# A change to a kernel

A Trainium2 kernel in raw Bass. Each change is traced through the code before it is run; then its result is given, and at the end why.

## The inputs

From the reference program:

~~~python
D_MODEL = 1024
BATCH = 1
SEQ = 512
DEPTH = 1
D_RWKV = D_MODEL
RWKV_HEAD = 64
RWKV_HEADS = D_RWKV // RWKV_HEAD
LORA_W = 64
LORA_A = 64
LORA_G = 128
DECAY_SCALE = math.exp(-0.5)
GN_EPS = 64e-5
D_CONV = D_MODEL
CONV_WIDTH = 31
N_EXPERTS = 64
TOP_K = 8
N_GROUPS = 8
TOPK_GROUPS = 4
D_EXPERT = 256
D_SHARED = 256
ROUTED_SCALE = 2.5
MOE_BLOCK = 1024
N_BRANCH = 2
LN_EPS = 1e-5
RW_SPLITS = (D_RWKV, D_RWKV, D_RWKV, LORA_W, LORA_W, LORA_A, LORA_A, LORA_G)
RW_COLS = sum(RW_SPLITS)
P_TOTAL = RW_COLS + 2 * D_CONV + N_BRANCH * D_MODEL
kernel_name = "hybrid_rwkv7_conformer_moe_encoder"
_drawn_inputs = setup_inputs
def setup_inputs(seed: int = 0) -> dict:
    key = jax.random.key(seed)
    ks = iter(jax.random.split(key, 48))
    L, D, E, F, Fs = DEPTH, D_MODEL, N_EXPERTS, D_EXPERT, D_SHARED
    beta = (8.0 * DEPTH) ** -0.25
    nrm = lambda shape, s: jax.random.normal(next(ks), shape, jnp.float32) * s
    uni = lambda shape, lo, hi: jax.random.uniform(next(ks), shape, jnp.float32, lo, hi)
    gain = lambda shape: 1.0 + nrm(shape, 0.05)
    return {
        "x": nrm((BATCH, SEQ, D), 1.0),
        "c": nrm((BATCH, D), 1.0),
        "ada_w": nrm((L, D, 6 * D), 0.5 * D ** -0.5),
        "ada_b": nrm((L, 6 * D), 0.02),
        "w_in": nrm((L, D, P_TOTAL), D ** -0.5),
        "shift_mu": uni((L, 2, RW_COLS), 0.0, 0.5),
        "w0": uni((L, 2, D_RWKV), -5.0, 1.0),
        "w_up": nrm((L, 2, LORA_W, D_RWKV), 0.1),
        "a0": nrm((L, 2, D_RWKV), 0.2),
        "a_up": nrm((L, 2, LORA_A, D_RWKV), 0.5 * LORA_A ** -0.5),
        "g_up": nrm((L, LORA_G, D_RWKV), LORA_G ** -0.5),
        "k_k": 0.85 + nrm((L, D_RWKV), 0.05),
        "k_a": gain((L, D_RWKV)),
        "r_k": nrm((L, RWKV_HEADS, RWKV_HEAD), 0.1),
        "lnx_w": gain((L, D_RWKV)),
        "lnx_b": nrm((L, D_RWKV), 0.02),
        "conv_w": nrm((L, CONV_WIDTH, D_CONV), CONV_WIDTH ** -0.5),
        "conv_b": nrm((L, D_CONV), 0.02),
        "cnorm_w": gain((L, D_CONV)),
        "cnorm_b": nrm((L, D_CONV), 0.02),
        "cpw_w": nrm((L, D_CONV, D), beta * D_CONV ** -0.5),
        "cpw_b": nrm((L, D), 0.02),
        "gate_b": nrm((L, N_BRANCH, D), 0.1),
        "w_o": nrm((L, D, D), beta * D ** -0.5),
        "ln1_w": gain((L, D)),
        "ln1_b": nrm((L, D), 0.02),
        "router_w": nrm((L, D, E), D ** -0.5),
        "router_b": nrm((L, E), 0.01),
        "exp_gate": nrm((L, E, D, F), D ** -0.5),
        "exp_up": nrm((L, E, D, F), D ** -0.5),
        "exp_down": nrm((L, E, F, D), beta * F ** -0.5),
        "sh_gate": nrm((L, D, Fs), D ** -0.5),
        "sh_up": nrm((L, D, Fs), D ** -0.5),
        "sh_down": nrm((L, Fs, D), beta * Fs ** -0.5),
        "ln2_w": gain((L, D)),
        "ln2_b": nrm((L, D), 0.02),
    }
def setup_inputs(seed=0):
    import zlib
    import numpy as np
    out = dict(_drawn_inputs(seed))
    spreads = {}
    factors = {'lnx_b': 2.804, 'conv_b': 2.867, 'cnorm_b': 3.016, 'ln2_b': 2.943, 'cnorm_w': 2.823}
    for name, (base, spread) in spreads.items():
        noise = np.random.default_rng([zlib.crc32(name.encode()), seed]).standard_normal(out[name].shape)
        drawn = base * np.exp(spread * noise) if base else spread * noise
        out[name] = __import__('jax').numpy.asarray(drawn.astype(out[name].dtype))
    for name, factor in factors.items():
        out[name] = (out[name] * factor).astype(out[name].dtype)
    return out
~~~

## The kernel

This version passes the check below. Parts that the changes do not touch are left out, as marked.

~~~python
from contextlib import ExitStack
import math
import concourse.bass as bass
from concourse import mybir
F32 = mybir.dt.float32
I32 = mybir.dt.int32
F32R = mybir.dt.float32r
ALU = mybir.AluOpType
ACT = mybir.ActivationFunctionType
AX_X = mybir.AxisListType.X
P = 128
T = 512
# ... lines 13 to 20 left out
def hold(pool, sem, value, held):
    pool.wait_ge(sem, value)
    pool.sem_inc(held, 1)
class Chain:
    def __init__(self, eng, sem, held=None):
        self.eng, self.sem, self.n, self.trip, self.held = eng, sem, 0, 0, held
    def enter(self, trip, length):
        self.trip, self.length, self.start = trip * length, length, self.n
# ... lines 29 to 31 left out
    def mark(self, ins):
        ins.then_inc(self.sem, 1)
        self.n += 1
    def wait(self, but=0):
        if self.held is None:
            self.eng.wait_ge(self.sem, self.trip + self.n - but)
        else:
            hold(self.eng, self.sem, self.trip + self.n, self.held)
    def __call__(self, ins):
        self.mark(ins)
        self.wait()
# ... lines 43 to 56 left out
HD = 64
C = 64
LEVELS = 6
# ... lines 60 to 63 left out
        ch(nc.gpsimd.affine_select(out=ap, in_=ap, compare_op=op, fill=0.0, base=base, pattern=pattern,
                                   channel_multiplier=mult))
# ... lines 66 to 93 left out
def modulation_and_norm(nc, g, x, c, ada_w, ada_b):
    with ExitStack() as ctx:
        s = Scope(nc, ctx, "mod")
        GROUP = 512
# ... lines 98 to 156 left out
        def _(v):
# ... lines 158 to 162 left out
            ch.wait()
# ... lines 164 to 167 left out
            for t in range(TT):
                nc.vector.tensor_scalar(xn[:, t, :], xs[:, t, :], mv[:, t, 0:1], rstd[:, t:t + 1],
                                        ALU.subtract, ALU.mult).then_inc(xn_done, 1)
            v.wait_ge(b_in, 16)
            for n in range(NG):
                v.wait_ge(mod_done, n + 1)
                cs = slice(n * GROUP, (n + 1) * GROUP)
                nc.vector.tensor_tensor(row[:, cs], acc[n][0:1, :], bias[:, cs], ALU.add).then_inc(row_done, 1)
# ... lines 176 to 185 left out
def projections_and_conv(nc, g, ada_w, ada_b, w_in, shift_mu, conv_w, conv_b, cnorm_w, cnorm_b, cpw_w, cpw_b, gate_b):
    with ExitStack() as ctx:
        s = Scope(nc, ctx, "proj")
        NK = len(KINDS)
# ... lines 190 to 201 left out
        aw_in, bias_in, mod_done, mod_read, mod_out = (s.sem(n) for n in "aw_in bias_in mod_done mod_read mod_out".split())
# ... lines 203 to 207 left out
        bank = [s.ps(f"bank{i}") for i in range(NK)]
# ... lines 209 to 212 left out
        held = s.sem("held")
# ... lines 214 to 216 left out
        read = [s.sem(f"read_{k}") for k in KINDS]
# ... lines 218 to 285 left out
        def _(pool):
            def low_part(j, n):
                hold(pool, w_high, n + 1, held)
                nc.gpsimd.tensor_tensor(w_lo[:, j], w[:, j], w_hi[:, j].bitcast(F32), ALU.subtract).then_inc(w_split, 1)
# ... lines 290 to 309 left out
        def _(pe):
# ... lines 311 to 315 left out
            def project(j, trip, free):
# ... lines 317 to 319 left out
                for k in range(KC):
                    if free is None and j == 0:
                        pe.wait_ge(u_split, k + 1)
                    ins = product(bank[j], j, k)
# ... lines 324 to 349 left out
            for n in range(KC):
# ... lines 351 to 355 left out
                for k in range(KC):
                    if n == 0:
                        pe.wait_ge(h_split, k + 1)
                    ins = product(bank[3 + n % 2], 3 + n % 2, k)
                ins.then_inc(cpw_done, 1)
        @block.scalar
        def _(act):
# ... lines 363 to 371 left out
            act.sem_inc(dv, 1)
            for sem in (*stored, mod_out):
                act.sem_inc(sem, 16)
            act.wait_ge(params, 16 * (2 + 6 + KC))
            act.wait_ge(dve, 2)
            def trip(i, ahead):
# ... lines 378 to 386 left out
                nc.scalar.activation(sg[:], bank[1][:], ACT.Sigmoid).then_inc(read[1], 1)
                split_next(1)
                for j in range(3):
                    finished(2 + j)
                    act.wait_ge(stored[j], 16 * (i + 1))
                    nc.scalar.activation(st[:, j], bank[2 + j][:], ACT.Copy, scale=mu[:, 2, bass.ds(j * KC + i, 1)]) \
                      .then_inc(base_done, 1)
                    split_next(2 + j)
                for j in range(2):
                    finished(5 + j)
                    act.wait_ge(stored[3 + j], 16 * (i + 1))
                    nc.scalar.activation(st[:, 3 + j], bank[5 + j][:], ACT.Sigmoid, bias=cols[:, 4 + j, bass.ds(i, 1)]) \
                      .then_inc(gated[j], 1)
                    act.wait_ge(gated[j], i + 1)
                    nc.scalar.sem_inc(read[5 + j], 1)
# ... lines 402 to 405 left out
            for j in range(3):
                act.wait_ge(tile_done, KC * NK + j + 1)
                act.wait_ge(stored[j], 16 * (KC + 1))
                nc.scalar.activation(st[:, j], bank[j][:], ACT.Copy, scale=mu[:, 2, 3 * KC + j:3 * KC + j + 1]) \
# ... lines 410 to 433 left out
        def _(v):
            v.sem_inc(h_used, 1)
            v.sem_inc(mod_read, 1)
            for k in range(KC):
                v.wait_ge(u_high, k + 1)
                nc.vector.tensor_tensor(u_lo[:, k], g["u1T"][:, k], u_hi[:, k].bitcast(F32), ALU.subtract).then_inc(u_split, 1)
# ... lines 440 to 447 left out
            def shift(j, tile, b, done, n_base):
                v.wait_ge(base_done, n_base)
                ch(nc.vector.scalar_tensor_tensor(st[:, j, 1:T], bank[b][:, 0:T - 1], mu[:, 0, tile], st[:, j, 1:T],
                                                  ALU.mult, ALU.add))
                nc.vector.scalar_tensor_tensor(st[:, j, 0:T - 1], bank[b][:, 1:T], mu[:, 1, tile], st[:, j, 0:T - 1],
                                               ALU.mult, ALU.add).then_inc(shifted[j], 1)
                v.wait_ge(shifted[j], done)
                v.sem_inc(read[b], 1)
            with v.Fori(0, KC) as i:
                ch.enter(i, 2 * CW - 1 + 3)
# ... lines 458 to 460 left out
                nc.vector.tensor_tensor(hp[:, PAD:PAD + T], bank[0][:], sg[:], ALU.mult).then_inc(dv, 1)
                v.wait_ge(dv, i + 2)
                v.sem_inc(read[0], 1)
                o = hc[:, bass.ds(i, 1), :].rearrange("p a t -> p (a t)")
                for j in range(CW):
                    for h in range(2):
                        half = slice(h * T // 2, (h + 1) * T // 2)
# ... lines 468 to 471 left out
                        else:
                            ch.wait(1)
                            ins = nc.vector.scalar_tensor_tensor(o[:, half], src, cwT[:, bass.ds(i, 1), j], o[:, half],
                                                                 ALU.mult, ALU.add)
                        if j < CW - 1 or h == 0:
                            ch.mark(ins)
                ins.then_inc(h_used, 1)
                ch.wait()
# ... lines 480 to 486 left out
            for j in range(3):
                shift(j, slice(3 * KC + j, 3 * KC + j + 1), j, KC + 1, 3 * KC + j + 1)
            v.wait_ge(mean_done, 1)
            for k in range(KC):
                nc.vector.tensor_tensor(hc[:, k], hc[:, k], pstat[:], ALU.subtract).then_inc(cent, 1)
# ... lines 492 to 497 left out
            def conv_low(n):
                v.wait_ge(c_high, n + 1)
                nc.vector.tensor_tensor(w_lo[:, 3 + n % 2], w[:, 3 + n % 2], w_hi[:, 3 + n % 2].bitcast(F32), ALU.subtract) \
# ... lines 501 to 503 left out
            for k in range(KC):
                v.wait_ge(h_high, k + 1)
                nc.vector.tensor_tensor(u_lo[:, k], hc[:, k], u_hi[:, k].bitcast(F32), ALU.subtract).then_inc(h_split, 1)
            for n in range(KC):
# ... lines 508 to 511 left out
                nc.vector.scalar_tensor_tensor(yo[:, n % 2], bank[3 + n % 2][:], cols[:, 3, n:n + 1], gb[:, n % 2],
                                               ALU.add, ALU.mult).then_inc(cpw_read, 1)
                v.wait_ge(cpw_read, n + 1)
                v.sem_inc(yb_done, 1)
# ... lines 516 to 531 left out
NCH = T // C
# ... lines 533 to 535 left out
NU = 4
# ... lines 537 to 566 left out
def job_steps(p, d, first, last):
    fill = lambda at: fill_steps(d, p, at, first, last)
    steps = [(("T", d, X, 0), p) for X in range(2)] + fill("A0")
    for j in range(1, LEVELS):
        steps += [(("U", d, X, j), p) for X in range(2)] + [(("V", d, X, j), p) for X in range(2)]
        steps += fill(f"B{j}")
        if j < LEVELS - 1:
# ... lines 574 to 617 left out
def rwkv(nc, g, w0, w_up, a0, a_up, g_up, k_k, k_a, r_k, lnx_w, lnx_b):
    uses = BankUses()
    with ExitStack() as ctx:
# ... lines 621 to 637 left out
        QR = [s.sb(f"QR{d}", [P, NCH, 2, C]) for d in range(2)]
# ... lines 639 to 642 left out
        RBs = [s.sb(f"RB{d}", [P, NCH, 3, P]) for d in range(2)]
# ... lines 644 to 648 left out
        Tn, Tt, U = (s.sb(n, [P, NCH, P]) for n in ("Tn", "Tt", "U"))
        Sb = s.sb("Sb", [P, 2, P])
        yt = s.sb("yt", [P, T])
        fin = s.sb("fin", [P, 2, T])
        mlow, mup, mg, sum64, mean64, cmask = (g[n] for n in MASKS)
        sq2 = s.sb("sq2", [P, T])
        fsqb = s.sb("fsqb", [P, T])
        bank = [s.ps(f"bank{i}") for i in range(8)]
        full = [s.sem(f"full{i}") for i in range(8)]
        free = [s.sem(f"free{i}") for i in range(8)]
# ... lines 659 to 665 stand in the diff
            a = ap.unsqueeze(1)
            return a.broadcast_to([P, n] + list(ap.shape[1:]))
        def wait_full(eng, step, pair):
            b, n = uses(step, pair)
            eng.wait_ge(full[b], n + 1)
            return bank[b]
        def now_read(ins, step, pair):
# ... lines 673 to 676 left out
        def _(sp):
# ... lines 678 to 684 left out
            def load_pair(i):
# ... lines 686 to 688 left out
                for d in range(2):
                    rows = slice(d * HD, (d + 1) * HD)
# ... lines 691 to 700 left out
            def trip(i):
                sp.wait_ge(S["in_used"], i + 1)
                sp.wait_ge(S["bon_done"], i + 1)
                sp.wait_ge(S["wst_used"], i + 1)
                load_pair(i + 1)
                sp.wait_ge(S["fin_done"], i + 2)
# ... lines 707 to 710 left out
        def _(pool):
            ch = Chain(pool, S["pchain"], S["held"])
            pool.sem_inc(S["job_done"], 1)
            def prep(i, d, q, first=False, zeroed=None):
                v3 = lambda ap: ap.rearrange("p (n c) -> p n c", c=C)
                hold(pool, S["th"], q + 1, S["held"])
                if d == 1:
                    ch(nc.gpsimd.tensor_tensor(sq[:], inb[:, 0], kd[:, 0], ALU.mult))
                    ch(nc.gpsimd.tensor_scalar(sq[:], sq[:], pc[:, 7:8], None, ALU.mult))
                    pool.sem_inc(S["rkk"], 1)
                if not first:
                    hold(pool, S["exps"], q, S["held"])
                    hold(pool, S["scanned"], q, S["held"])
                nc.gpsimd.tensor_scalar(lw[:], tw[:], -DS / 2, -DS / 2, ALU.mult, ALU.add).then_inc(S["logw"], 1)
                ch.mark(nc.gpsimd.tensor_scalar(kd[:, d], ta[:], pc[:, 5:6], pc[:, 6:7], ALU.mult, ALU.add))
                ch(nc.gpsimd.tensor_scalar(bb[:], ta[:], 0.5, 0.5, ALU.mult, ALU.add))
                ch.mark(nc.gpsimd.tensor_tensor(kd[:, d], kd[:, d], inb[:, 1], ALU.mult))
                hold(pool, S["scanned"], q + 1, S["held"])
                nc.gpsimd.tensor_tensor(Es[:], Ls[:], lw[:], ALU.subtract).then_inc(S["edone"], 1)
                if d == 0:
                    hold(pool, S["kk_rn"], 4 * (i + 1), S["held"])
                    ch(nc.gpsimd.tensor_tensor(kk[:], kk[:], nrm[:], ALU.mult))
                ch(nc.gpsimd.tensor_tensor(bb[:], bb[:], kk[:], ALU.mult))
                if not first:
                    hold(pool, S["job_done"], q, S["held"])
                hold(pool, S["exps"], q + 1, S["held"])
                if zeroed is not None:
                    pool.wait_ge(S["zeroed"], zeroed)
                ch.mark(nc.gpsimd.tensor_tensor(QR[d][:, :, 0], v3(kk[:]), v3(eE[:]), ALU.mult))
                ch.mark(nc.gpsimd.tensor_tensor(QR[d][:, :, 1], v3(inb[:, 0]), v3((eL if d == 0 else eE)[:]), ALU.mult))
                ch.wait()
                for h in range(2):
                    rows, cs = slice(h * HD, (h + 1) * HD), slice(h * C, (h + 1) * C)
                    for dst, a, b in ((Qb[d][rows, :, cs], kk, eE), (KB[d][rows, :, 0, cs], None, eN),
                                      (KB[d][rows, :, 1, cs], bb, eN)):
                        src = kd[rows, d] if a is None else a[rows]
                        ch.mark(nc.gpsimd.tensor_tensor(dst, v3(src), v3(b[rows]), ALU.mult))
                    if d == 0:
                        ch.mark(nc.gpsimd.tensor_copy(Vbd[rows, :, cs], v3(inb[rows, 2])))
                ch.wait()
                pool.sem_inc(S["bd_ready"], 1)
                if d == 1:
                    pool.sem_inc(S["in_used"], 1)
                    hold(pool, S["bo_copied"], i + 1, S["held"])
                    ch(nc.gpsimd.tensor_tensor(bon[:], bon[:], inb[:, 2], ALU.mult))
                    pool.sem_inc(S["bon_done"], 1)
            prep(0, 0, 0, first=True, zeroed=4)
            prep(0, 1, 1, zeroed=5)
            with pool.Fori(0, PAIRS - 1) as i:
                ch.enter(i, 30)
# ... lines 761 to 763 left out
        @block.tensor
        def _(pe):
            def begin(step, pair):
                b, n = uses(step, pair)
                pe.wait_ge(free[b], n + 1)
                return bank[b]
            def end(ins, step, pair):
# ... lines 771 to 776 stand in the diff
                end(mm(begin((which, d), p)[:], wst[:, d, w], lo[:, w]), (which, d), p)
            def norm_kk(p):
                pe.wait_ge(S["kk_sq"], p.n + 1)
                end(mm(begin(("SS", 0), p)[:], sum64[:], sq2[:]), ("SS", 0), p)
            def mean(p):
                pe.wait_ge(S["job_done"], 2 * p.n + 3)
                end(mm(begin(("MEAN",), p)[:], mean64[:], yt[:]), ("MEAN",), p)
            def variance(p):
                pe.wait_ge(S["fsq"], p.n + 1)
                end(mm(begin(("VAR",), p)[:], mean64[:], fsqb[:]), ("VAR",), p)
            def bonus_and_gate(p):
                pe.wait_ge(S["rkk"], p.n + 1)
                end(mm(begin(("BO", 1), p)[:], sum64[:], sq[:]), ("BO", 1), p)
                pe.wait_ge(S["gst_ready"], 16 * (p.n + 1))
                end(mm(begin(("G", 1), p)[:], gst[:], lo[:, 2]), ("G", 1), p)
                b, n = uses(("G", 1), p)
                pe.wait_ge(full[b], n + 1)
                pe.sem_inc(S["wst_used"], 1)
            def gram(step, p):
                which, d, X = step
                o = begin(step, p)
                for u in range(NU):
                    c = NU * X + u
                    ins = mm(o[:, u * P:(u + 1) * P], KB[d][:, c, 1 if which == "GB" else 0],
# ... lines 801 to 810 left out
            def values(step, p):
# ... lines 812 to 815 left out
                for u in range(NU):
                    c = NU * X + u
                    ins = mm(o[:, u * P:(u + 1) * P], MKs[d][:, c, 0], Vtm[:, c])
                end(ins, step, p)
            def fill(at, p, d, first, last):
                for step, q in fill_steps(d, p, at, first, last):
                    if step[0] in ("ZW", "ZA"):
                        low_rank(q, step[1], step[0])
                    elif step[0] in ("TQ", "TK", "TB", "TV"):
                        turn(step, q)
                    elif step[0] == "MV":
                        values(step, q)
                    else:
# ... lines 829 to 834 stand in the diff
            low_rank(zero, 0, "ZW")
            low_rank(zero, 0, "ZA")
            pe.wait_ge(S["bd_ready"], 1)
            for step, p in gram_steps(0, zero):
                gram(step, p)
            def job(p, d, first=False, last=False):
                J = 2 * p.n + d
                RB, MK = RBs[d], MKs[d]
                for j in range(LEVELS):
                    if j > 0:
# ... lines 845 to 860 stand in the diff
                    if j < LEVELS - 1:
                        for X in range(2):
                            pe.wait_ge(S["tt_ready"], 12 * J + 2 * j + X + 1)
                            o = begin(("T", d, X, j), p)
                            for u in range(NU):
                                ins = nc.tensor.transpose(o[:, u * P:(u + 1) * P], Tt[:, NU * X + u], g["ident"][:])
# ... lines 867 to 870 left out
                for X, n in groups(d):
                    pe.wait_ge(S["w_ready"], 2 * J + X + 1)
                    pe.wait_ge(S["tt_ready"], 12 * J + 2 * (LEVELS - 1) + X + 1)
                    o = begin(("AC", d, X, n), p)
                    for m in range(2):
                        c = NU * X + 2 * n + m
                        ins = mm(o[:, m * 256:(m + 1) * 256], Tt[:, c], W[:, c].rearrange("p a t -> p (a t)"))
                    end(ins, ("AC", d, X, n), p)
                for k, (X, n) in enumerate(groups(d)):
                    pe.wait_ge(S["ac_ready"], 4 * J + k + 1)
                    o = begin(("PR", d, X, n), p)
                    for m in range(2):
                        c = NU * X + 2 * n + m
                        ins = mm(o[:, m * 256:(m + 1) * 256], AC[:, c, 0], RB[:, c, 1:3].rearrange("p a t -> p (a t)"))
                    end(ins, ("PR", d, X, n), p)
                grams = [] if last else gram_steps(1 - d, p if d == 0 else p.next())
                for n, c in enumerate(order(d)):
# ... lines 888 to 891 left out
                    if n < NCH - 1:
                        os_ = begin(("S", d, n), p)[:, 0:P]
                        mm(os_, Kt[:, c], Vtm[:, c], True, False)
                        ins = mm(os_, RB[:, c, 1], AC[:, c, 1], False, n == 0)
                        if n == 0:
                            end(ins, ("S", d, n), p)
                    mm(y, Vtm[:, c], MK[:, c, 1], True, False)
                    ins = mm(y, AC[:, c, 1], RB[:, c, 2], False, n == 0)
# ... lines 900 to 903 left out
                    if n > 0:
                        pe.wait_ge(S["s_ready"], 7 * J + n)
                        pe.wait_ge(S["pr_ready"], 4 * J + n // 2 + 1)
                        if n < NCH - 1:
                            end(mm(os_, PR[:, c, 0], Sb[:, n % 2], False, True), ("S", d, n), p)
                        ins = mm(y, Sb[:, n % 2], PR[:, c, 1], False, True)
# ... lines 910 to 920 left out
        def _(act):
            ch = Chain(act, S["achain"])
            act.sem_inc(S["fin_done"], 1)
# ... lines 924 to 931 left out
            def signal(step, p, sem):
                b, n = uses(step, p)
                act.wait_ge(free[b], n + 2)
                act.sem_inc(S[sem], 1)
            def squares(p):
                act.wait_ge(S["in_ready"], 48 * (p.n + 1))
                act.wait_ge(S["pc_ready"], p.n + 1)
                ch.mark(nc.scalar.activation(kk[:], inb[:, 1], ACT.Copy, scale=pc[:, 4:5]))
                nc.scalar.activation(sq2[:], inb[:, 1], ACT.Square, scale=pc[:, 4:5]).then_inc(S["kk_sq"], 1)
            def norm_root(p):
                o = wait_full(act, ("SS", 0), p)
                now_read(nc.scalar.activation(nrm[:], o[:], ACT.Sqrt), ("SS", 0), p)
                ch.wait()
# ... lines 945 to 952 left out
            def exps(d, q, part):
                if part == 0:
                    act.wait_ge(S["edone"], q + 1)
                    ch.mark(nc.scalar.activation(eE[:], Es[:], ACT.Exp))
                    ch.mark(nc.scalar.activation(eN[:], Ls[:], ACT.Exp, scale=-1.0))
                    return
                if d == 0:
                    ch.mark(nc.scalar.activation(eL[:], Ls[:], ACT.Exp))
                v = Ls[:].rearrange("p (n c) -> p n c", c=C)
                end_ = C - 1 if d == 0 else 0
                ch(nc.scalar.activation(GC[:, d], v[:, :, end_], ACT.Exp))
                act.sem_inc(S["exps"], 1)
# ... lines 965 to 980 left out
            def deviation(p):
                o = wait_full(act, ("VAR",), p)
                now_read(nc.scalar.activation(fsqb[:], o[:], ACT.Sqrt, bias=g["eps"][:, 1:2]), ("VAR",), p)
                signal(("VAR",), p, "fstd")
            def affine(p):
                act.wait_ge(S["fnorm"], p.n + 1)
                one = bass.ds(p.n, 1)
                nc.scalar.activation(yt[:], yt[:], ACT.Identity, scale=lnx[:, 0, one], bias=lnx[:, 1, one]) \
                  .then_inc(S["faff"], 1)
            def job(p, d, first=False, last=False):
                for j in range(LEVELS - 1):
                    if j > 0:
                        turned(f"B{j}", p, d)
                    for X in range(2):
                        copied(("T", d, X, j), p, four(Tn, X))
# ... lines 996 to 1019 left out
                for X, n in groups(d):
                    cs = slice(NU * X + 2 * n, NU * X + 2 * n + 2)
                    o = wait_full(act, ("AC", d, X, n), p)
                    now_read(nc.scalar.activation(AC[:, cs].rearrange("p u a t -> p u (a t)"),
                                                  o[:].rearrange("p (u a) -> p u a", u=2), ACT.Copy), ("AC", d, X, n), p)
                    signal(("AC", d, X, n), p, "ac_ready")
                if d == 0:
                    act.wait_ge(S["fin_done"], p.n + 1)
# ... lines 1028 to 1039 left out
            with act.Fori(0, PAIRS - 1) as i:
                ch.enter(i, 8)
                job(Pair(i, 0), 1)
                job(Pair(i, 1), 0)
                ch.leave(PAIRS - 1)
            last = Pair(None, PAIRS - 1)
            job(last, 1, last=True)
            square_centred(last)
            deviation(last)
            affine(last)
# ... lines 1050 to 1055 stand in the diff
            ch(nc.vector.tensor_scalar(par[:, :, 5], par[:, :, 5], 0.5, None, ALU.mult))
            ch(nc.vector.tensor_scalar(par[:, :, 6], par[:, :, 5], -1.0, 1.0, ALU.mult, ALU.add))
            def signal(step, p, sem):
                b, n = uses(step, p)
                v.wait_ge(free[b], n + 2)
                v.sem_inc(S[sem], 1)
            def pick(p):
# ... lines 1063 to 1066 left out
            def kk_inverse(quarter):
                cs = slice(quarter * P, (quarter + 1) * P)
                nc.vector.reciprocal(nrm[:, cs], nrm[:, cs]).then_inc(S["kk_rn"], 1)
            def scan(d, q, first=False):
# ... lines 1071 to 1073 left out
                r = slice(None) if d == 0 else slice(None, None, -1)
                nc.vector.tensor_tensor_scan(Ls[:, r], cmask[:], lw[:, r], 0.0, ALU.mult, ALU.add).then_inc(S["scanned"], 1)
            def gram_read(step, p):
                which, d, X = step
                cs = slice(NU * X, NU * X + NU)
                o4 = wait_full(v, step, p)[:].rearrange("p (u a t) -> p u a t", u=NU, a=2)
                dst = RBs[d][:, cs, 0:3:2] if which == "GB" else MKs[d][:, cs]
                for h in range(2):
                    rows, fs = slice(h * HD, (h + 1) * HD), slice(h * C, (h + 1) * C)
                    ins = nc.vector.tensor_tensor(dst[rows, :, :, fs], o4[rows],
                                                  mg[rows, d, :, fs].unsqueeze(1).broadcast_to([HD, NU, 2, C]), ALU.mult)
                    if h == 0:
                        ch.mark(ins)
                now_read(ins, step, p)
                if which == "GK":
                    ch.wait()
                    signal(step, p, "mk_ready")
            def inverse_start(p, d):
# ... lines 1092 to 1094 left out
                ch.wait()
                for X in range(2):
                    cs = slice(NU * X, NU * X + NU)
                    ch.mark(nc.vector.tensor_tensor(Tt[:, cs], RBs[d][:, cs, 0], rep(m1t[:, 0], NU), ALU.mult))
                ch.wait()
                for X in range(2):
                    cs = slice(NU * X, NU * X + NU)
                    nc.vector.tensor_tensor(Tt[:, cs], rep(g["ident"][:], NU), Tt[:, cs], ALU.subtract) \
                      .then_inc(S["tt_ready"], 1)
            def centre(p):
                o = wait_full(v, ("MEAN",), p)
                now_read(nc.vector.tensor_tensor(yt[:], yt[:], o[:], ALU.subtract), ("MEAN",), p)
                signal(("MEAN",), p, "cent")
            def inverse_deviation(p, quarter):
                v.wait_ge(S["fstd"], p.n + 1)
                cs = slice(quarter * P, (quarter + 1) * P)
                ch.mark(nc.vector.reciprocal(fsqb[:, cs], fsqb[:, cs]))
            def normalize(p):
                ch.wait()
                nc.vector.tensor_tensor(yt[:], yt[:], fsqb[:], ALU.mult).then_inc(S["fnorm"], 1)
            def merge(p):
                v.wait_ge(S["faff"], p.n + 1)
# ... lines 1117 to 1121 left out
                nc.vector.tensor_tensor(g["u1T"][:, bass.ds(p.n, 1), :].rearrange("p a t -> p (a t)"), yt[:], fin[:, 1],
                                        ALU.add).then_inc(S["fin_done"], 1)
                v.wait_ge(S["fin_done"], p.n + 2)
# ... lines 1125 to 1133 left out
            for t in (Qb[1][:], KB[1][:], *(RB[:, :, 0:3:2] for RB in RBs), *(MK[:] for MK in MKs), PR[:, :, 1]):
                ch.mark(nc.vector.memset(t, 0.0))
            ch.wait()
            v.sem_inc(S["zeroed"], 1)
# ... lines 1138 to 1141 left out
            def job(p, d, first=False, last=False):
# ... lines 1143 to 1146 left out
                for j in range(1, LEVELS):
                    for X in range(2):
                        cs = slice(NU * X, NU * X + NU)
                        o = wait_full(v, ("U", d, X, j), p)
                        ins = nc.vector.tensor_tensor(U[:, cs], o[:].rearrange("p (u t) -> p u t", u=NU),
                                                      rep(mj[:, j], NU), ALU.mult)
                        now_read(ins, ("U", d, X, j), p)
                        signal(("U", d, X, j), p, "u_ready")
                    if j in (3, 4) and d == 1 and not last:
                        kk_inverse(1 if j == 3 else 3)
                    if j == 1 and d == 0 and not first:
                        centre(p.before())
                    if j in (3, 4) and d == 0 and not first:
                        inverse_deviation(p.before(), 0 if j == 3 else 2)
# ... lines 1161 to 1169 stand in the diff
                    if j in (3, 4) and d == 0 and not first:
                        inverse_deviation(p.before(), 1 if j == 3 else 3)
                        if j == 4:
                            normalize(p.before())
                    if j == 2 and d == 1 and not last:
                        kk_scale(p.next())
                        kk_inverse(0)
# ... lines 1177 to 1181 left out
                for X, n in groups(d):
                    cs = slice(NU * X + 2 * n, NU * X + 2 * n + 2)
                    o = wait_full(v, ("PR", d, X, n), p)
                    o4 = o[:].rearrange("p (u a t) -> p u a t", u=2, a=2)
                    ch.mark(nc.vector.tensor_tensor(PR[:, cs, 0], rep(g["ident"][:], 2), o4[:, :, 0], ALU.subtract))
                    for h in range(2):
                        rows, fs = slice(h * HD, (h + 1) * HD), slice(h * C, (h + 1) * C)
                        ins = nc.vector.tensor_tensor(PR[rows, cs, 1, fs], QR[d][rows, cs, 1], o4[rows, :, 1, fs], ALU.subtract)
                        if h == 0:
                            ch.mark(ins)
                    now_read(ins, ("PR", d, X, n), p)
                    ch.wait()
                    signal(("PR", d, X, n), p, "pr_ready")
                grams = [] if last else gram_steps(1 - d, p if d == 0 else p.next())
                for n in range(NCH):
# ... lines 1197 to 1205 left out
                    o4 = o[:].rearrange("p (u a) -> p u a", u=NU)
                    cs = order(d)[NU * half:NU * half + NU]
                    for h in range(2):
                        rows, fs = slice(h * HD, (h + 1) * HD), slice(h * C, (h + 1) * C)
                        y3 = yt[rows].rearrange("p (n c) -> p n c", c=C)
                        y3 = y3[:, cs[0]:cs[-1] + 1] if d == 0 else y3[:, cs[-1]:cs[0] + 1][:, ::-1]
                        src = o4[rows, :, fs]
                        ins = (nc.vector.tensor_copy(y3, src) if d == 0 else
                               nc.vector.tensor_tensor(y3, y3, src, ALU.add))
                        if h == 0:
                            ch.mark(ins)
                    now_read(ins, ("Y", d, half), p)
                    b, m = uses(("Y", d, half), p)
                    v.wait_ge(free[b], m + 2)
                ch.wait()
# ... lines 1221 to 1227 stand in the diff
            last = Pair(None, PAIRS - 1)
            job(last, 1, last=True)
            centre(last)
            for quarter in range(4):
                inverse_deviation(last, quarter)
            normalize(last)
            merge(last)
E = 64
F_EXP = 256
# ... lines 1237 to 1251 left out
def mix_and_route(nc, g, x, w_o, ln1_w, ln1_b, router_w, router_b, sh_gate, sh_up, sh_down):
    with ExitStack() as ctx:
# ... lines 1254 to 1269 left out
        hs = s.sb("hs", [P, 2, T])
# ... lines 1271 to 1282 left out
        before = s.sb("before", [P, P])
# ... lines 1284 to 1290 left out
        bank = [s.ps(f"bank{i}") for i in range(8)]
        (u2_normed, scaled, x_in, rows_in, sh_in, mixed, mix_read, var1, std1, u2_ready, tp_done, tp_read, u2_out, z_ready, z_out,
# ... lines 1293 to 1296 left out
         pos_done pos_read cnt_done nb_ready ci_done m_ready eb_done x1_out pc acc_sem row1""").split())
# ... lines 1298 to 1353 left out
        def _(pe):
            for t in range(TT):
                for k in range(KC):
                    if t == 0:
                        pe.wait_ge(wo_in[k], 16)
                    for h in range(2):
                        ins = nc.tensor.matmul(bank[2 * t + h][:], g["u1T"][:, k, t * P:(t + 1) * P],
# ... lines 1361 to 1363 left out
            for t in range(TT):
                pe.wait_ge(u2_ready, t + 1)
                for h in range(2):
# ... lines 1367 to 1369 left out
                    for k in range(4):
                        ins = nc.tensor.transpose(bank[n % 2][:, k * P:(k + 1) * P], xs[:, t, (4 * h + k) * P:(4 * h + k + 1) * P],
# ... lines 1372 to 1375 left out
            for t in range(TT):
                for k in range(KC):
                    ins = nc.tensor.matmul(bank[2][:, t * E:(t + 1) * E], u2T[:, k, t * P:(t + 1) * P], rw[:, k],
# ... lines 1379 to 1381 left out
            for f in range(2):
                for w in range(2):
                    for k in range(KC):
                        ins = nc.tensor.matmul(bank[4 + 2 * f + w][:], shw[:, k, w, f * P:(f + 1) * P], u2T[:, k],
# ... lines 1386 to 1388 left out
            for t in range(TT):
                for h in range(2):
# ... lines 1391 to 1393 left out
                    for f in range(2):
                        ins = nc.tensor.matmul(bank[n % 2][:], hT[:, f, t * P:(t + 1) * P], shd[:, f, h * 512:(h + 1) * 512],
# ... lines 1396 to 1399 left out
            for t in range(TT):
                o = bank[3][:, t * E:(t + 1) * E]
# ... lines 1402 to 1404 left out
            for t in range(TT):
                ins = nc.tensor.matmul(bank[2][0:E, 0:1], A[:, t], ones[:, 0:1], start=(t == 0), stop=(t == TT - 1))
            ins.then_inc(cnt_done, 1)
            pe.wait_ge(nb_ready, 1)
            nc.tensor.matmul(bank[4][0:E, 0:1], upto[0:E, 0:E], nb[:], start=True, stop=True).then_inc(ci_done, 1)
            pe.wait_ge(m_ready, 1)
            nc.tensor.matmul(bank[5][:, 0:NBT], ones[0:E], M[:], start=True, stop=True)
            nc.tensor.matmul(bank[6][:, 0:NBT], nbr[:], M[:], start=True, stop=True)
            nc.tensor.matmul(bank[7][:, 0:1], nbr[:], ones[0:E, 0:1], start=True, stop=True).then_inc(eb_done, 1)
        @block.scalar
        def _(act):
# ... lines 1416 to 1418 left out
            for t in range(TT):
                act.wait_ge(logit, TT)
                nc.scalar.activation(sc[:, t], bank[2][:, t * E:(t + 1) * E], ACT.Sigmoid).then_inc(score, 1)
            for f in range(2):
                act.wait_ge(h_done, 2 * f + 1)
                nc.scalar.activation(hs[:, f], bank[4 + 2 * f][:], ACT.Silu).then_inc(sh_silu, 1)
            for n in range(2 * TT):
                act.wait_ge(y_done, n + 1)
                nc.scalar.activation(yo[:, n // 2, (n % 2) * 512:(n % 2 + 1) * 512], bank[n % 2][:], ACT.Copy) \
                   .then_inc(y_read, 1)
        @block.vector
        def _(v):
            ch = Chain(v, dve)
            v.wait_ge(rows_in, 80)
            ch.mark(nc.vector.tensor_scalar(rows[:, 0], rows[:, 0], 1.0, None, ALU.add))
            ch(nc.vector.tensor_scalar(rows[:, 3], rows[:, 3], 1.0, None, ALU.add))
            v.wait_ge(x_in, 16)
            def norm(src, dst, n):
                for h in range(2):
                    ch.mark(nc.vector.bn_stats(st[:, h], src[:, h * 512:(h + 1) * 512]))
                ch.wait()
# ... lines 1440 to 1442 left out
                return nc.vector.tensor_scalar(dst, src, mv[:, 0:1], rstd[:, n:n + 1], ALU.subtract, ALU.mult)
            for t in range(TT):
                v.wait_ge(mixed, t + 1)
                for h in range(2):
                    hs_ = slice(h * 512, (h + 1) * 512)
                    nc.vector.tensor_tensor(tmp[:, hs_], bank[2 * t + h][:], rows[:, 0, hs_], ALU.mult).then_inc(mix_read, 1)
# ... lines 1449 to 1456 left out
            for n in range(2 * TT):
                t, h = n // 2, n % 2
                v.wait_ge(tp_done, n + 1)
                nc.vector.tensor_copy(u2T[:, 4 * h:4 * h + 4, t * P:(t + 1) * P],
                                      bank[n % 2][:].rearrange("p (k t) -> p k t", k=4)).then_inc(tp_read, 1)
            v.wait_ge(rt_in, 32)
            v.wait_ge(consts, N_CONSTS)
            for t in range(TT):
                v.wait_ge(score, t + 1)
                ch(nc.vector.tensor_tensor(sel[:, t], sc[:, t], rb[:], ALU.add))
                for q in range(GROUPS):
                    ch.mark(nc.vector.max(m8[:, t, q], sel[:, t, q * PER_GROUP:(q + 1) * PER_GROUP]))
                ch.wait()
# ... lines 1470 to 1479 left out
                v.sem_inc(a_ready, 1)
# ... lines 1481 to 1484 left out
                if t < 2:
                    v.wait_ge(h_done, 2 * t + 2)
                    v.wait_ge(sh_silu, t + 1)
                    nc.vector.tensor_tensor(hT[:, t], hs[:, t], bank[5 + 2 * t][:], ALU.mult).then_inc(up_read, 1)
            for t in range(TT):
                v.wait_ge(pos_done, TT)
                nc.vector.scalar_tensor_tensor(g["pg"][:, :, t, 0], bank[3][:, t * E:(t + 1) * E], 1.0, A[:, t],
                                               ALU.add, ALU.mult).then_inc(pos_read, 1)
            v.wait_ge(cnt_done, 1)
            for j in range(4):
                ch.mark(nc.vector.tensor_scalar(cnt[:, j:j + 1], bank[2][0:E, 0:1], float(P * j), None, ALU.is_gt))
            ch.wait()
            ch(nc.vector.tensor_reduce(nb[:], cnt[:], AX_X, ALU.add))
            v.sem_inc(nb_ready, 1)
            v.wait_ge(ci_done, 1)
            ch(nc.vector.tensor_copy(ci[:], bank[4][0:E, 0:1]))
            ch.mark(nc.vector.tensor_scalar(M[:], iob[:], ci[:], None, ALU.is_ge))
            ch(nc.vector.tensor_scalar(nbr[:], ones[0:E], nb[:], None, ALU.mult))
            v.sem_inc(m_ready, 1)
            v.wait_ge(eb_done, 1)
            ch.mark(nc.vector.tensor_scalar(g["table"][0:1, 0:NBT], bank[5][0:1, 0:NBT], float(E - 1), None, ALU.min))
            ch.mark(nc.vector.tensor_copy(g["table"][0:1, NBT:NBT + 1], bank[7][0:1, 0:1]))
            ch(nc.vector.tensor_copy(g["c0"][:], bank[6][:, 0:NBT]))
            ch(nc.vector.tensor_tensor(g["c0"][:], g["place"][:, 0, 0:NBT], g["c0"][:], ALU.subtract))
            ch(nc.vector.tensor_scalar(g["c0"][:], g["c0"][:], float(P), -float(P), ALU.mult, ALU.add))
def moe(nc, g, exp_gate, exp_up, exp_down, ln2_w, ln2_b):
    with ExitStack() as ctx:
# ... lines 1512 to 1516 left out
        S_ = s.sb("S", [P, TT, P])
        pos = s.sb("pos", [P, TT])
        hs, hm = s.sb("hs", [P, F_EXP]), s.sb("hm", [P, F_EXP])
# ... lines 1520 to 1538 left out
        (s_built, i_done, i_ready, x_zero, x_turned, x_read, silu_done, hm_done, h_turned, h_read,
         y0_read, y1_read, dch, held) = (s.sem(n) for n in (
             "s_built i_done i_ready x_zero x_turned x_read silu_done hm_done h_turned h_read "
             "y0_read y1_read dch held").split())
# ... lines 1543 to 1573 left out
        def _(pool):
            def gather(b, q):
                hold(pool, i_ready, b + 1, held)
# ... lines 1577 to 1584 left out
            def body(b, p, i):
                hold(pool, x_turned, 2 * b + 2, held)
                gather(b + AHEAD, (p + AHEAD) % SLOTS)
                hold(pool, y0_read, b + 2, held)
                hold(pool, y1_read, b + 2, held)
# ... lines 1590 to 1592 left out
                hold(pool, added, 16 * (b + 1), held)
                pool.sem_inc(y_free[p], 1)
# ... lines 1595 to 1598 left out
        def _(pe):
# ... lines 1600 to 1612 left out
            for sem in (*h_done, *d_done, *y_free, y0_read, y1_read):
                pe.sem_inc(sem, 1)
# ... lines 1615 to 1644 left out
        def _(act):
# ... lines 1646 to 1651 left out
            def body(b, p, i):
                act.wait_ge(h_done[p], i + 2)
                nc.scalar.activation(hs[:], pH[:, 0:F_EXP], ACT.Silu).then_inc(silu_done, 1)
# ... lines 1655 to 1664 left out
        def _(v):
# ... lines 1666 to 1673 left out
            def rows(b, q):
# ... lines 1675 to 1681 left out
                ch.wait()
# ... lines 1683 to 1686 left out
            def body(b, p, i):
# ... lines 1688 to 1691 left out
                nc.vector.tensor_tensor(hm[:], hs[:], pH[:, F_EXP:2 * F_EXP], ALU.mult).then_inc(hm_done, 1)
# ... lines 1693 to 1701 left out
def last_norm(nc, g, out):
    with ExitStack() as ctx:
# ... lines 1704 to 1730 left out
        def _(v):
            ch = Chain(v, dve)
            for t in range(TT):
# ... lines 1734 to 1738 left out
                ch.wait()
# ... lines 1740 to 1807 left out
~~~

## The check

Each version is built for the chip and then run in the instruction-level simulator with its race detector on. The run must end, and the outputs must be finite and agree with the reference within bounds. A version can fail by a data race, a semaphore race, a deadlock, NaN or inf, wrong values, a read of memory that it has not written, or a refusal by the build. The simulator fills memory that was never written with NaN and refuses most reads of bytes that still belong to an earlier tile.

## Change 1, to the kernel above

~~~diff
--- before.py
+++ after.py
@@ -659,7 +659,7 @@
         names = """zeroed params lora_in lora_ready in_ready pc_ready wst_ready gst_ready fin_ready kk_sq kk_norm kk_rn
             kk_done in_used logw scanned edone th ta_done exps bd_ready rb_ready mk_ready tt_ready t_ready u_ready
             tm_ready v_ready w_ready ac_ready pr_ready s_ready job_done rkk bo_copied g_copied bon_done cent fsq
-            fstd frs fnorm faff fin_done vchain pchain achain wst_used held""".split()
+            fstd frs fnorm faff fin_done vchain pchain achain wst_used held tiled cleared""".split()
         S = {n: s.sem(n) for n in names}
         block = ctx.enter_context(nc.Block())
         def rep(ap, n):
@@ -771,6 +771,11 @@
                 ins.then_inc(full[uses(step, pair)[0]], 1)
             def mm(out, lhsT, rhs, start=True, stop=True):
                 return nc.tensor.matmul(out, lhsT, rhs, start=start, stop=stop)
+            def by_head(o, u, lhsT, rhs):
+                for h in range(2):
+                    hs = slice(h * HD, (h + 1) * HD)
+                    ins = mm(o[hs, u * P + h * C:u * P + (h + 1) * C], lhsT[hs, hs], rhs[hs, hs])
+                return ins
             def low_rank(p, d, which):
                 pe.wait_ge(S["wst_ready"], 64 * (p.n + 1))
                 w = 0 if which == "ZW" else 1
@@ -829,6 +834,7 @@
                         {"SS": norm_kk, "MEAN": mean, "VAR": variance}[step[0]](q)
             for sem in free:
                 pe.sem_inc(sem, 1)
+            pe.wait_ge(S["cleared"], len(bank))
             pe.wait_ge(S["lora_ready"], 2)
             zero = Pair(None, 0)
             norm_kk(zero)
@@ -845,16 +851,18 @@
                         for X in range(2):
                             pe.wait_ge(S["t_ready"], 10 * J + 2 * (j - 1) + X + 1)
                             o = begin(("U", d, X, j), p)
+                            pe.sem_inc(S["tiled"], 1)
                             for u in range(NU):
                                 c = NU * X + u
-                                ins = mm(o[:, u * P:(u + 1) * P], RB[:, c, 0], Tn[:, c])
+                                ins = by_head(o, u, RB[:, c, 0], Tn[:, c])
                             end(ins, ("U", d, X, j), p)
                         for X in range(2):
                             pe.wait_ge(S["u_ready"], 10 * J + 2 * (j - 1) + X + 1)
                             o = begin(("V", d, X, j), p)
+                            pe.sem_inc(S["tiled"], 1)
                             for u in range(NU):
                                 c = NU * X + u
-                                ins = mm(o[:, u * P:(u + 1) * P], U[:, c], Tt[:, c])
+                                ins = by_head(o, u, U[:, c], Tt[:, c])
                             end(ins, ("V", d, X, j), p)
                     if j > 0:
                         fill(f"B{j}", p, d, first, last)
@@ -1050,6 +1058,8 @@
         @block.vector
         def _(v):
             ch = Chain(v, S["vchain"])
+            for b in bank:
+                nc.vector.memset(b[:], 0.0).then_inc(S["cleared"], 1)
             nc.vector.memset(wst[:], 0.0).then_inc(S["zeroed"], 1)
             v.wait_ge(S["params"], 160)
             ch(nc.vector.tensor_scalar(par[:, :, 0:4], par[:, :, 0:4], 0.5, None, ALU.mult))
@@ -1161,9 +1171,14 @@
                     for X in range(2):
                         cs = slice(NU * X, NU * X + NU)
                         o = wait_full(v, ("V", d, X, j), p)
-                        ins = nc.vector.tensor_tensor(Tt[:, cs], Tt[:, cs], o[:].rearrange("p (u t) -> p u t", u=NU),
-                                                      ALU.subtract)
+                        o4 = o[:].rearrange("p (u t) -> p u t", u=NU)
+                        for h in range(2):
+                            hs = slice(h * HD, (h + 1) * HD)
+                            ins = nc.vector.tensor_tensor(Tt[hs, cs, hs], Tt[hs, cs, hs], o4[hs, :, hs], ALU.subtract)
+                            if h == 0:
+                                ch.mark(ins)
                         now_read(ins, ("V", d, X, j), p)
+                        ch.wait()
                         signal(("V", d, X, j), p, "tt_ready")
                     if j == 1 and d == 0:
                         scan(1, 2 * p.n + 1)
@@ -1221,7 +1236,7 @@
                 v.sem_inc(S["job_done"], 1)
             job(zero, 0, first=True)
             with v.Fori(0, PAIRS - 1) as i:
-                ch.enter(i, 40)
+                ch.enter(i, 40 + 4 * (LEVELS - 1))
                 job(Pair(i, 0), 1)
                 job(Pair(i, 1), 0)
                 ch.leave(PAIRS - 1)
~~~

### Trace

1. The hunks in order.
- Hunk 1 adds semaphores `tiled` and `cleared`.
- Hunk 2 adds `by_head`: two 64×64 matmuls per chunk, on partitions 0:64 and 64:128 of `lhsT`, `rhs` and the PSUM output.
- Hunk 3 makes PE wait for `cleared >= 8`.
- Hunk 4 replaces the full U and V matmuls with `by_head` and adds `pe.sem_inc(S["tiled"], 1)` after each `begin`.
- Hunk 5 adds eight VectorE memsets of `bank[0..7]`, each raising `cleared`.
- Hunk 6 splits the V update of `Tt` into two per-head subtracts, with one `ch.mark` and one `ch.wait()`.
- Hunk 7 raises the vector chain's trip length from 40 to 60.

2. Chain count. Each V read adds one mark (`if h == 0: ch.mark(ins)`). A job has j = 1..5 and X = 0,1, so 10 marks; a trip has two jobs, so 20. The constant is 40 + 4·5 = 60. The first job runs before `ch.enter` with `trip` 0, so its 10 marks sit in `n`. On trip 0 a wait asks for `n`, on trip 1 for 60 + `n`, on trip i for 60·i + `n`. The counts agree.

3. `cleared` and the memsets. VectorE writes fp32 zeros into PSUM, a 4-byte write that is legal for it. PE executes `pe.wait_ge(S["cleared"], len(bank))` before `norm_kk(zero)`, its first matmul. All eight increments come from VectorE, and the wait asks for the final value 8. ScalarE and VectorE reads of a bank follow `full[b]`, which follows PE's wait. The memsets need nothing from PE, so no cycle forms. The `free` increments come before the new wait and are unchanged.

4. `tiled`. It rises 4 per level, 20 per job, two jobs per pair. `PAIRS` is left out; with 16 heads in pairs it would be 8, giving 320. No printed line waits on it, so no wait can be met wrongly. It is a sequencer instruction on PE. The Trainium skill, "PSUM — Partial Sum Buffer", states that such an increment waits only for dispatch, not completion, so it orders no matmul against another. The Trainium skill does not say what range a semaphore holds.

5. Shapes in `by_head`. For u = 0, h = 0: out `o[0:64, 0:64]`, `lhsT[0:64, 0:64]`, `rhs[0:64, 0:64]`. For u = 0, h = 1: out `o[64:128, 64:128]`, operands `[64:128, 64:128]`. For u = 3, h = 1: out `o[64:128, 448:512]`. Both operands start on the same partition, 0 or 64, and the output starts on 0 or 64. These are legal tile positions (0,0) and (64,64). K = 64, M = 64, N = 64, within one bank. Every matmul has `start=True, stop=True`, so cleared written-bits affect no accumulation.

6. Values, U. `RB[:, c, 0]` is zeroed by `memset` over `RB[:, :, 0:3:2]` and `gram_read` writes only `dst[rows, :, :, fs]`, so it is block-diagonal. `Tt` starts as `ident − RB·m1t`, block-diagonal given finite `m1t`, and `Tn` is its transpose. The diagonal blocks of the product equal the per-head products. The off-diagonal blocks of the U bank are no longer written, yet the unchanged line reads the whole bank: `U[:, cs] = o * rep(mj[:, j], NU)`. Those bytes hold zeros from the memset or finite results of earlier steps on that bank, so memory never written is not read; this is what hunk 5 closes. The off-diagonal of `U` may now be garbage, but the V matmul reads only `U[hs, hs]`. No other printed line reads `U`. Should the simulator treat bytes with cleared written-bits as unread-able, a fault would appear here; the PSUM page says such bytes keep old data, readable by VectorE.

7. Values and order, V. The subtracts touch only `Tt[hs, cs, hs]` and `o4[hs, :, hs]`, exactly the bytes `by_head` wrote. The off-diagonal of `Tt` keeps the zeros of `inverse_start`, which the AC matmul needs. Both SBUF and PSUM operands start on the same partition. The h = 0 write is covered by `ch.wait()`, the h = 1 write by `signal` waiting on `free[b] >= n + 2`; `tt_ready` follows both. The bank is released by the h = 1 instruction alone; the h = 0 read precedes it on VectorE's FIFO queue, and `gram_read` uses this form too. PE's next `begin` on that bank could formally precede h = 0's completion only if VectorE finished out of order; this is a small residual risk.

8. Row tiles in one bank. In each U or V step PE issues eight matmuls back to back into one bank, alternating row tile 0 (partitions 0:64 of the operands) and row tile 64. No wait separates h = 0 from h = 1; the only completion increment is `end` on the last. Do they conflict? The same skill page quotes the tiling guide: different column tiles may share a bank on disjoint partitions, but different row tiles may not access one bank at the same time, and software must synchronise them. Tiles (0,0) and (64,64) differ in row tile as well as column tile. The Trainium skill, "TensorE: Matmul & The Clock Gate", states that matmuls on distinct row groups run concurrently, starting a few nanoseconds apart, so queue order does not separate them.

9. The counter-argument. The measured collision is for row tiles writing one bank × quadrant. Here h = 0 writes quadrants 0–1 and h = 1 writes quadrants 2–3, with disjoint columns. Consecutive writes to one quadrant (u = 0, h = 0 and u = 1, h = 0) come from the same row tile and are ordered by the queue. A check per bank × quadrant therefore finds no pair. A second neighbour: the full 128-row matmuls of fills and transposes against the 64-row ones go to other banks or pass through `begin`, which waits on a reader of the previous use. So the only open pair is h = 0 against h = 1, in different quadrants. The added `tiled` increment after `begin` sits exactly at the switch into tiled matmuls and is consistent with a version already adjusted around that boundary.

10. Weighing. Counts, values and initialisation close in steps 2 to 7. The riskiest new access is the pair of row-tile writes into one bank. The vendor's wording is per bank and would make it a conflict at the first U step (j = 1, X = 0 of the first job) on every schedule; the measured rule is per quadrant, and `o[hs, ...]` puts the two tiles in disjoint quadrants, which closes it under that rule. The measured rule is the better supported one. The forecast is a narrow pass, with a PSUM bank conflict as the main alternative.

Verdict before the run: it passes the check (chance of passing: 55 in 100).

### Result

The version passed the check. It also gave the right result on a Trainium2 chip.

## Why change 1 passed

A near version read memory that it had not written, or went out of bounds:

~~~text
RuntimeError: Attempt to read data for psum tensor rwkv_bank7 (id: 24) accessed memory that's potentially conflicting with
  - proj_pstat (line 53, 
~~~

From that version to this one:

~~~diff
--- before.py
+++ after.py
@@ -660,5 +660,5 @@
             kk_done in_used logw scanned edone th ta_done exps bd_ready rb_ready mk_ready tt_ready t_ready u_ready
             tm_ready v_ready w_ready ac_ready pr_ready s_ready job_done rkk bo_copied g_copied bon_done cent fsq
-            fstd frs fnorm faff fin_done vchain pchain achain wst_used held tiled""".split()
+            fstd frs fnorm faff fin_done vchain pchain achain wst_used held tiled cleared""".split()
         S = {n: s.sem(n) for n in names}
         block = ctx.enter_context(nc.Block())
@@ -835,4 +835,5 @@
             for sem in free:
                 pe.sem_inc(sem, 1)
+            pe.wait_ge(S["cleared"], len(bank))
             pe.wait_ge(S["lora_ready"], 2)
             zero = Pair(None, 0)
@@ -1058,4 +1059,6 @@
         def _(v):
             ch = Chain(v, S["vchain"])
+            for b in bank:
+                nc.vector.memset(b[:], 0.0).then_inc(S["cleared"], 1)
             nc.vector.memset(wst[:], 0.0).then_inc(S["zeroed"], 1)
             v.wait_ge(S["params"], 160)
~~~

`by_head` writes only the diagonal blocks `o[hs, u * P + h * C:u * P + (h + 1) * C]`, half of the bank. The unchanged U read still takes the whole bank: `nc.vector.tensor_tensor(U[:, cs], o[:].rearrange(...), rep(mj[:, j], NU), ALU.mult)`. Before the change the full matmuls `o[:, u * P:(u + 1) * P]` wrote all 512 columns on 128 partitions, which protected that read.

The rule comes from the check: the simulator refuses most reads of bytes that still belong to an earlier tile. The near version lacked the memsets and read `rwkv_bank7` while bytes still belonged to `proj_pstat`. The message, as far as it is printed, names no reading instruction. The reader is likely this U read, since the V read takes only `o4[hs, :, hs]`.

`nc.vector.memset(b[:], 0.0).then_inc(S["cleared"], 1)` writes every bank under its new name. `pe.wait_ge(S["cleared"], len(bank))` holds PE's first matmul until all eight have completed. The V matmul reads only `U[hs, hs]`, so stale off-diagonal values never reach it.

The two row tiles in one bank write partitions 0:64 and 64:128. The Trainium skill, "PSUM — Partial Sum Buffer", quotes the vendor's ban per bank but measures collisions per bank × quadrant. The race detector reported nothing, and the chip run gave the right result.

The trace in hindsight. Step 6 decided it: it named the whole-bank U read of blocks that `by_head` skips and credited the memsets. The near version's message, which names only the bank and the earlier tile, fits that, and adding the memsets and the wait removed the fault. Step 2's count holds: 5 × 2 × 2 = 20, 40 + 20 = 60. Steps 8 to 10 ranked the row-tile pair as the main risk; the result settles it for this layout, in the checker and in the chip run. Step 6's doubt about reading bytes with cleared written-bits and step 7's doubt about the h = 0 read raised no fault. Step 4 guessed `PAIRS` = 8, step 6 assumed `Tn` is the transpose from left-out lines, and step 9's remark on `tiled` was a guess.

To carry over. When a matmul is narrowed to write only part of a PSUM bank, list every reader of that bank. Where one still reads all of it, check that the skipped bytes are written under the bank's current name first, with a wait that puts that write before the first matmul.
